# Reordered start-up of the first layer: adaLN strips, parameter transpose, a split first projection load and PE filler matmuls

A Trainium2 kernel in raw Bass, reviewed for correctness before it was run.

## The reference

~~~python
import math
import jax, jax.numpy as jnp
from jax import lax
import numpy as np
D_MODEL = 1024
BATCH = 1
SEQ = 256
DEPTH = 2
D_MIX = D_MODEL
D_ATTN = D_MIX // 2
D_CONV = D_MIX - D_ATTN
N_HEADS = 4
QK_NOPE = 128
QK_ROPE = 64
V_HEAD = D_ATTN // N_HEADS
Q_LORA = 256
KV_LORA = 128
CONV_WIDTH = 3
D_IN = Q_LORA + KV_LORA + QK_ROPE + 3 * D_CONV
ROPE_BASE = 10000.0
Q_BLOCK = 128
D_FF = 2816
N_EXPERTS = 8
TOP_K = 2
D_FF_EXPERT = 3584
N_DENSE = (DEPTH + 1) // 2
N_MOE = DEPTH // 2
RMS_EPS = 1e-6
LN_EPS = 1e-5
DEEPNORM_ALPHA = (2 * DEPTH) ** 0.25
DEEPNORM_BETA = (8 * DEPTH) ** -0.25
ADA_INIT_SCALE = 0.1
kernel_name = "hybrid_mla_shortconv_moe_deepnorm_adaln"
def rms_norm(x, g):
    xf = x.astype(jnp.float32)
    y = xf * lax.rsqrt(jnp.mean(xf * xf, axis=-1, keepdims=True) + RMS_EPS)
    return (y * g.astype(jnp.float32)).astype(x.dtype)
def layer_norm(x, g, b):
    xf = x.astype(jnp.float32)
    mu = jnp.mean(xf, axis=-1, keepdims=True)
    var = jnp.mean(jnp.square(xf - mu), axis=-1, keepdims=True)
    y = (xf - mu) * lax.rsqrt(var + LN_EPS) * g.astype(jnp.float32) + b.astype(jnp.float32)
    return y.astype(x.dtype)
def rope_angles(positions):
    inv_freq = ROPE_BASE ** (-jnp.arange(0, QK_ROPE, 2, dtype=jnp.float32) / QK_ROPE)
    ang = positions.astype(jnp.float32)[..., None] * inv_freq
    return jnp.cos(ang), jnp.sin(ang)
def apply_rope(x, cos, sin):
    half = x.shape[-1] // 2
    x1 = x[..., :half].astype(jnp.float32)
    x2 = x[..., half:].astype(jnp.float32)
    y = jnp.concatenate([x1 * cos - x2 * sin, x2 * cos + x1 * sin], axis=-1)
    return y.astype(x.dtype)
def causal_mla_attention(q_nope, q_rope, k_nope, k_rope, v):
    b, s, h, _ = q_nope.shape
    nb = s // Q_BLOCK
    scale = (QK_NOPE + QK_ROPE) ** -0.5
    qn = q_nope.reshape(b, nb, Q_BLOCK, h, QK_NOPE).transpose(1, 0, 2, 3, 4)
    qr = q_rope.reshape(b, nb, Q_BLOCK, h, QK_ROPE).transpose(1, 0, 2, 3, 4)
    key_pos = jnp.arange(s)
    def one_block(args):
        qn_b, qr_b, i = args
        sc = (jnp.einsum('bqhd,bkhd->bhqk', qn_b, k_nope)
              + jnp.einsum('bqhr,bkr->bhqk', qr_b, k_rope)).astype(jnp.float32) * scale
        q_pos = i * Q_BLOCK + jnp.arange(Q_BLOCK)
        mask = key_pos[None, :] <= q_pos[:, None]
        sc = jnp.where(mask[None, None], sc, jnp.finfo(jnp.float32).min)
        p = jax.nn.softmax(sc, axis=-1).astype(v.dtype)
        return jnp.einsum('bhqk,bkhd->bqhd', p, v)
    out = lax.map(one_block, (qn, qr, jnp.arange(nb)))
    return out.transpose(1, 0, 2, 3, 4).reshape(b, s, h * V_HEAD)
def causal_short_conv(u, w):
    s = u.shape[1]
    up = jnp.pad(u, ((0, 0), (CONV_WIDTH - 1, 0), (0, 0)))
    return sum(w[j] * up[:, j:j + s] for j in range(CONV_WIDTH))
def hybrid_mixer(h, cos, sin, w_in, q_norm_g, kv_norm_g, w_uq, w_ukv, conv_w, mix_norm_g, w_o):
    b, s, _ = h.shape
    z = h @ w_in
    o1 = Q_LORA
    o2 = o1 + KV_LORA
    o3 = o2 + QK_ROPE
    o4 = o3 + D_CONV
    o5 = o4 + D_CONV
    c_q, c_kv, k_rope = z[..., :o1], z[..., o1:o2], z[..., o2:o3]
    gate_b, gate_c, u = z[..., o3:o4], z[..., o4:o5], z[..., o5:]
    q = (rms_norm(c_q, q_norm_g) @ w_uq).reshape(b, s, N_HEADS, QK_NOPE + QK_ROPE)
    kv = (rms_norm(c_kv, kv_norm_g) @ w_ukv).reshape(b, s, N_HEADS, QK_NOPE + V_HEAD)
    q_nope, q_rope = q[..., :QK_NOPE], q[..., QK_NOPE:]
    k_nope, v = kv[..., :QK_NOPE], kv[..., QK_NOPE:]
    q_rope = apply_rope(q_rope, cos[:, :, None, :], sin[:, :, None, :])
    k_rope = apply_rope(k_rope, cos, sin)
    attn = causal_mla_attention(q_nope, q_rope, k_nope, k_rope, v)
    conv = gate_b * causal_short_conv(gate_c * u, conv_w)
    y = jnp.concatenate([rms_norm(attn, mix_norm_g[:D_ATTN]),
                         rms_norm(conv, mix_norm_g[D_ATTN:])], axis=-1)
    return y @ w_o
def swiglu(h, wg, wu, wd):
    return (jax.nn.silu(h @ wg) * (h @ wu)) @ wd
def top2_moe(h, router_w, router_b, wg, wu, wd):
    b, s, d = h.shape
    t = h.reshape(b * s, d)
    logits = (t @ router_w).astype(jnp.float32) + router_b.astype(jnp.float32)
    top_v, top_i = lax.top_k(logits, TOP_K)
    gates = jax.nn.softmax(top_v, axis=-1)
    combine = jnp.sum(jax.nn.one_hot(top_i, N_EXPERTS, dtype=jnp.float32) * gates[..., None], axis=1)
    combine = combine.astype(h.dtype)
    out = jnp.zeros_like(t)
    for e in range(N_EXPERTS):
        out = out + combine[:, e:e + 1] * swiglu(t, wg[e], wu[e], wd[e])
    return out.reshape(b, s, d)
def setup_inputs(seed: int = 0) -> dict:
    key = jax.random.key(seed)
    ks = iter(jax.random.split(key, 32))
    nrm = lambda shape, std: jax.random.normal(next(ks), shape, jnp.float32) * std
    gain = lambda shape: 1.0 + nrm(shape, 0.01)
    L = DEPTH
    x = nrm((BATCH, SEQ, D_MODEL), 1.0)
    c = nrm((BATCH, D_MODEL), 1.0)
    positions = (jnp.arange(SEQ, dtype=jnp.int32)[None, :]
                 + jax.random.randint(next(ks), (BATCH, 1), 0, 1024, dtype=jnp.int32))
    b_ada = nrm((L, 6, D_MODEL), 0.01)
    b_ada = b_ada.at[:, 2].add(1.0).at[:, 5].add(1.0).reshape(L, 6 * D_MODEL)
    return {
        "x": x,
        "c": c,
        "positions": positions,
        "w_in": nrm((L, D_MODEL, D_IN), D_MODEL ** -0.5),
        "q_norm_g": gain((L, Q_LORA)),
        "kv_norm_g": gain((L, KV_LORA)),
        "w_uq": nrm((L, Q_LORA, N_HEADS * (QK_NOPE + QK_ROPE)), Q_LORA ** -0.5),
        "w_ukv": nrm((L, KV_LORA, N_HEADS * (QK_NOPE + V_HEAD)), KV_LORA ** -0.5),
        "conv_w": nrm((L, CONV_WIDTH, D_CONV), CONV_WIDTH ** -0.5),
        "mix_norm_g": gain((L, D_MIX)),
        "w_o": nrm((L, D_MIX, D_MODEL), D_MIX ** -0.5 * DEEPNORM_BETA),
        "w_ada": nrm((L, D_MODEL, 6 * D_MODEL), D_MODEL ** -0.5 * ADA_INIT_SCALE),
        "b_ada": b_ada,
        "ln1_g": gain((L, D_MODEL)),
        "ln1_b": nrm((L, D_MODEL), 0.01),
        "ln2_g": gain((L, D_MODEL)),
        "ln2_b": nrm((L, D_MODEL), 0.01),
        "ffn_w_gate": nrm((N_DENSE, D_MODEL, D_FF), D_MODEL ** -0.5),
        "ffn_w_up": nrm((N_DENSE, D_MODEL, D_FF), D_MODEL ** -0.5),
        "ffn_w_down": nrm((N_DENSE, D_FF, D_MODEL), D_FF ** -0.5 * DEEPNORM_BETA),
        "moe_router_w": nrm((N_MOE, D_MODEL, N_EXPERTS), D_MODEL ** -0.5),
        "moe_router_b": nrm((N_MOE, N_EXPERTS), 0.01),
        "moe_w_gate": nrm((N_MOE, N_EXPERTS, D_MODEL, D_FF_EXPERT), D_MODEL ** -0.5),
        "moe_w_up": nrm((N_MOE, N_EXPERTS, D_MODEL, D_FF_EXPERT), D_MODEL ** -0.5),
        "moe_w_down": nrm((N_MOE, N_EXPERTS, D_FF_EXPERT, D_MODEL), D_FF_EXPERT ** -0.5 * DEEPNORM_BETA),
    }
def reference(x, c, positions, w_in, q_norm_g, kv_norm_g, w_uq, w_ukv, conv_w, mix_norm_g, w_o,
              w_ada, b_ada, ln1_g, ln1_b, ln2_g, ln2_b, ffn_w_gate, ffn_w_up, ffn_w_down,
              moe_router_w, moe_router_b, moe_w_gate, moe_w_up, moe_w_down):
    cos, sin = rope_angles(positions)
    c_act = jax.nn.silu(c)
    for l in range(DEPTH):
        mod = (c_act @ w_ada[l] + b_ada[l])[:, None, :]
        shift1, scale1, gate1, shift2, scale2, gate2 = jnp.split(mod, 6, axis=-1)
        h = x * (1 + scale1) + shift1
        y = hybrid_mixer(h, cos, sin, w_in[l], q_norm_g[l], kv_norm_g[l], w_uq[l], w_ukv[l],
                         conv_w[l], mix_norm_g[l], w_o[l])
        x = layer_norm(DEEPNORM_ALPHA * x + gate1 * y, ln1_g[l], ln1_b[l])
        h = x * (1 + scale2) + shift2
        if l % 2 == 0:
            i = l // 2
            f = swiglu(h, ffn_w_gate[i], ffn_w_up[i], ffn_w_down[i])
        else:
            i = l // 2
            f = top2_moe(h, moe_router_w[i], moe_router_b[i], moe_w_gate[i], moe_w_up[i], moe_w_down[i])
        x = layer_norm(DEEPNORM_ALPHA * x + gate2 * f, ln2_g[l], ln2_b[l])
    return x
_drawn_inputs = setup_inputs
def setup_inputs(seed=0):
    import zlib
    import numpy as np
    out = dict(_drawn_inputs(seed))
    spreads = {}
    factors = {'q_norm_g': 6.894,
     'kv_norm_g': 8.0,
     'mix_norm_g': 8.0,
     'ln1_g': 2.713,
     'ln2_g': 3.415,
     'moe_router_b': 31.567,
     'ln2_b': 2.863}
    for name, (base, spread) in spreads.items():
        noise = np.random.default_rng([zlib.crc32(name.encode()), seed]).standard_normal(out[name].shape)
        drawn = base * np.exp(spread * noise) if base else spread * noise
        out[name] = __import__('jax').numpy.asarray(drawn.astype(out[name].dtype))
    for name, factor in factors.items():
        out[name] = (out[name] * factor).astype(out[name].dtype)
    return out
~~~

## The kernel before

This version passed the check below.

Parts that the change does not touch are left out, as marked.

~~~python
from contextlib import ExitStack
import numpy as np
import concourse.bass as bass
from concourse import mybir
F32 = mybir.dt.float32
F32R = mybir.dt.float32r
I32 = mybir.dt.int32
ALU = mybir.AluOpType
ACT = mybir.ActivationFunctionType
AX_X = mybir.AxisListType.X
P = 128
D = 1024
KC = D // P
T = 256
TT = T // P
L = 2
HEADS, NOPE, ROPE, VH = 4, 128, 64, 128
HALF = ROPE // 2
Q_LORA, KV_LORA = 256, 128
ZA = Q_LORA + KV_LORA + ROPE
D_CONV = 512
CC = D_CONV // P
FF = 2816
FF_STEPS = FF // 256
E = 8
FE = 3584
E_STEPS = FE // 512
OVER = 3
ITEMS = E + OVER
SCALE = float(NOPE + ROPE) ** -0.5
ALPHA = float((2 * L) ** 0.25)
RMS_EPS, LN_EPS = 1e-6, 1e-5
MASKED = -1e30
ROPE_BASE = 10000.0
TWO_PI = 2.0 * np.pi
RING = 7
SLOT = 4096
RING_PAD = 224
HALF_PAD = 128
UNIT = 1024
SRING = 4
ERING = 6
HEAD = 6
SCATTER_BANKS = ((5, 6), (7, 2))
GATE_BANKS = (0, 7)
FF_UNITS = 6 * (FF_STEPS - 1) + 2
E_UNITS = 12 * E_STEPS
E_LOADS = 3 * E_STEPS
TURNED_AT = (55, 58)
SMALL = (("q_norm_g", Q_LORA // P), ("kv_norm_g", KV_LORA // P), ("mix_norm_g", KC), ("conv_w", 3 * CC),
         ("ln1_g", KC), ("ln1_b", KC), ("ln2_g", KC), ("ln2_b", KC))
PRM_AT = {name: L * sum(rows for _, rows in SMALL[:n]) for n, (name, _) in enumerate(SMALL)}
PRM = L * sum(rows for _, rows in SMALL)
PRM_LOADS = len(SMALL)
VECS = 6
GATES = (2, 5)
BANK7 = [("ada", 0, 0, 0), "params", ("ada", 0, 1, 0)]
PE_ROWS = (1, 2, 3)
BANK7 += [("ada", 0, 2, 0), ("ada", 0, 2, 1), ("ada", 0, 3, 0), ("ssq_conv", 0), ("ada", 0, 4, 0), ("ssq_attn", 0)]
BANK7 += [("ada", 0, 5, 0), ("ada", 0, 5, 1), ("ada", 1, 0, 0), ("ada", 1, 0, 1), ("ada", 1, 1, 0), ("ada", 1, 1, 1)]
BANK7 += [("ada", 1, 2, 0), ("ada", 1, 2, 1), ("ada", 1, 3, 0), ("ada", 1, 3, 1), ("ada", 1, 4, 0)]
TURNED = ((1, 0), (1, 1), (1, 3))
BANK7 += [("ssq_conv", 1), ("ada", 1, 5, 0), ("ada", 1, 5, 1), ("ssq_attn", 1)]
ADA_ORDER = [("ada", l, n) for l in range(L) for n in range(2 * VECS)]
FF_ADA = [("ada", 0, 10), ("ada", 0, 11)] + [("ada", 1, n) for n in range(FF_STEPS - 2)]
EARLY = 4
MIX_UNITS = 12
MRING = 3
MIX_ADA = (((5, 6), (7,), (8, 9)), ((), (9, 10), (11,)))
def split2pi():
    parts, rest = [], TWO_PI
    for bits in (8, 9, 9):
        scale = 2.0 ** (bits - 1 - np.floor(np.log2(abs(rest))))
        part = float(np.floor(rest * scale) / scale)
        parts.append(part)
        rest -= part
# ... lines 77 to 82 left out
def trunk(nc, a, out):
    with ExitStack() as ctx:
        def sb(name, shape, dt=F32, stack=ctx):
            return stack.enter_context(nc.sbuf_tensor(name, shape, dt))
        sems = {}
        def sem(name):
            sems[name] = ctx.enter_context(nc.semaphore(name))
            return sems[name]
        ps = ctx.enter_context(nc.psum_tensor("ps", [P, 8, 512], F32))
# ... lines 92 to 182 left out
        xn_rows = nc.dram_tensor("xn_rows", [T, D], F32, kind="Internal").ap()
        y_rows = nc.dram_tensor("y_rows", [(E - 1) * P, D], F32, kind="Internal").ap()
# ... lines 185 to 230 left out
        slot_rows = att_tmp
        y_first, y_second = (x_sb[:, 0, :], slot_rows[:, :]), (gate1[:, :], ada_bias[:, :])
        y_gated, spare = gate1, gate1
        f_hi = [w_hi[:, k, :] for k in range(SRING)]
        f_hi += [hx_lo0[:, :, :].rearrange("p c t -> p (c t)"), hx_hi1[:, :, :].rearrange("p c t -> p (c t)")]
        e_hi = [w_hi[:, k, :] for k in range(SRING)]
        e_hi += [hx_lo0[:, :, :].rearrange("p c t -> p (c t)"), e_hi5[:, :]]
        xg_hi, xg_lo, xg = h_hi[:, :, 0:P], h_lo[:, :, 0:P], h_t[:, :, 0:P]
        slot_full = [sem(f"slot_full{k}") for k in range(RING)]
        half_full = [sem(f"half_full{k}") for k in range(EARLY)]
        ada_set, ada_summed = sem("ada_set"), sem("ada_summed")
        c_loaded, pos_loaded, bias_loaded = sem("c_loaded"), sem("pos_loaded"), sem("bias_loaded")
        bias_zero, ident_ready = sem("bias_zero"), sem("ident_ready")
        unit_hi, unit_lo, unit_used = sem("unit_hi"), sem("unit_lo"), sem("unit_used")
        prm_loaded, x_loaded, ln_loaded, rt_loaded = (sem("prm_loaded"), sem("x_loaded"), sem("ln_loaded"),
                                                      sem("rt_loaded"))
        const_order, consts = sem("const_order"), sem("consts")
        dve_order, act_order = sem("dve_order"), sem("act_order")
        bank7_full, bank7_free = sem("bank7_full"), sem("bank7_free")
# ... lines 250 to 288 left out
        def strip_src(l, n):
            vec, kh = n // 2, n % 2
            return a["w_ada"][l][kh * 512:(kh + 1) * 512, vec * D:(vec + 1) * D].rearrange("(c p) n -> p c n", p=P)
        def win_src(l, lo, hi):
            return a["w_in"][l][:, lo:hi].rearrange("(c p) n -> p c n", p=P)
        loads = []
        def load_ada(l, n):
            k = ADA_ORDER.index(("ada", l, n))
            src, parts = strip_src(l, n), 2 if k < EARLY else 1
            loads.append((("ada", l, n), [(q * SLOT // parts, (q + 1) * SLOT // parts, 4 // parts,
                                           src[:, q * 4 // parts:(q + 1) * 4 // parts, :]) for q in range(parts)],
                          (bank7_full, BANK7.index(("ada", l, n // 2, 0)) + 1) if k < EARLY else (ada_summed, k + 1)))
        def load_pe(name, parts, released):
            loads.append((name, parts, released))
        for n in range(4):
            load_ada(0, n)
        for l in range(L):
            z0 = ZA
            load_pe(("wa", l), [(0, KC * ZA, KC, win_src(l, 0, ZA))], (za_mm, TT * (l + 1)))
            load_pe(("wb", l), [(0, SLOT, KC, win_src(l, z0, z0 + D_CONV))], (mix_used, MIX_UNITS * l + 4))
            load_pe(("wc", l), [(0, SLOT, KC, win_src(l, z0 + D_CONV, z0 + 2 * D_CONV))], (mix_used, MIX_UNITS * l + 8))
            for n in ((4,) if l == 0 else ()) + MIX_ADA[l][0]:
                load_ada(l, n)
            load_pe(("wu", l), [(0, SLOT, KC, win_src(l, z0 + 2 * D_CONV, z0 + 3 * D_CONV))], (mix_used, MIX_UNITS * l + 12))
            for n in MIX_ADA[l][1]:
                load_ada(l, n)
            load_pe(("qkv", l), [(0, 2 * 768, 2, a["w_uq"][l].rearrange("(c p) n -> p c n", p=P)),
                                 (2 * 768, 2 * 768 + 1024, 1, a["w_ukv"][l].rearrange("(c p) n -> p c n", p=P))], (v_mm, l + 1))
# ... lines 317 to 332 left out
                    if s >= 1:
                        rows = slice((s - 1) * 256, s * 256)
                        end = ff_first_unit(s) + 6 if s < FF_STEPS else FF_UNITS
                        loads.append((("dn", s - 1), [
                            (0, 2048, 2, a["ffn_w_down"][0][rows, :].rearrange("(c p) n -> p c n", p=P))],
                            (unit_used, end)))
        place_of, full_at = {}, {}
        filled = [0] * RING
        for n, (name, parts, _) in enumerate(loads):
            filled[n % RING] += 16 * (1 if n < EARLY else len(parts))
            place_of[name] = n % RING
            full_at[name] = filled[n % RING]
        L0 = len(loads)
        def slot_of(name):
            return raw[place_of[name]][:, :]
        def low_of(name):
            return low[place_of[name]][:, :]
        def wait_load(eng, name):
            eng.wait_ge(slot_full[place_of[name]], full_at[name])
        def moe_slot(m):
            return (L0 + m) % RING
# ... lines 354 to 364 left out
        XT_BANK = ((0, 2), (2, 5), (0, 2), (0, 2))
        ACT_C, DVE_C = (0, 1, 2, 3), (4, 5, 6, 7)
# ... lines 367 to 372 left out
        def mix_weight(l, n):
            return (("wb", "wc", "wu")[n // 4], l), (n % 4) * UNIT, MIX_UNITS * l + n
        def ada_parts(l, vec):
            return 2 if vec in GATES or (l, vec) in TURNED else 1
        def bank7(use):
            return BANK7.index(use)
        def prm_col(l, name, k=0, n=1):
# ... lines 380 to 383 left out
        def _(sp):
            sp.dma_start(c_col[:, :], a["c"].rearrange("a (k p) -> p (a k)", p=P),
                         allow_slow_non_contiguous=True).then_inc(c_loaded, 16)
            for n, (name, parts, _) in enumerate(loads):
                if n >= RING:
                    s, value = loads[n - RING][2]
                    sp.wait_ge(s, value)
                for lo, hi, chunks, src in parts:
                    dst = raw[n % RING][:, lo:hi].rearrange("p (c n) -> p c n", c=chunks)
                    sp.dma_start(dst, src).then_inc(half_full[n] if n < EARLY and lo == 0 else slot_full[n % RING], 16)
                if name == ("ada", 0, 3):
                    for t in range(TT):
                        sp.dma_start(x_sb[:, t, :], a["x"][0, t * P:(t + 1) * P, :]).then_inc(x_loaded, 16)
            def expert_loads(i, e, first, store):
                for m, (kind, j) in enumerate(e_loads):
                    if store and m == RING:
                        sp.wait_ge(y_ready, 2 * i)
                        sp.dma_start(y_rows.rearrange("(e p) d -> e p d", p=P)[bass.ds(e - 1, 1), :, :].rearrange("a p d -> p (a d)"),
                                     y_out[:, :]).then_inc(rows_stored, 16)
                    if first and m < RING:
                        s, value = loads[L0 + m - RING][2]
                        sp.wait_ge(s, value)
                    else:
                        sp.wait_ge(unit_used, i * E_UNITS + (FF_UNITS + 4 * (m - RING + 1)))
                    if kind == "d":
                        src = a["moe_w_down"][0][bass.ds(e, 1), j * 512:(j + 1) * 512, :]
# ... lines 410 to 414 left out
                    dst = raw[k][:, :].rearrange("p (c n) -> p c n", c=4 if kind == "d" else KC)
                    sp.dma_start(dst, src).then_inc(slot_full[k], 16)
            expert_loads(0, 0, True, False)
            with sp.Fori(1, E) as e:
                expert_loads(e, e, False, True)
            sp.wait_ge(plan_ready, 1)
            n_items = sp.value_load(plan_i[0:1, 0:1], min_val=E, max_val=ITEMS)
            def overflow(r):
# ... lines 423 to 428 left out
            for t in range(TT):
                for half in range(2):
                    cols = slice(half * 512, (half + 1) * 512)
                    sp.wait_ge(x_ready, TT * (2 * L - 1) + 2 * t + half + 1)
                    sp.dma_start(out[0, t * P:(t + 1) * P, cols], x_out[:, t, cols]).then_inc(out_done, 16)
            sp.wait_ge(out_done, 16 * 2 * TT)
        @block.gpsimd
        def _(pool):
            pool.memset(ident[:, :], 0.0).then_inc(const_order, 1)
            pool.memset(ada_bias[:, :], 0.0).then_inc(bias_zero, 1)
            pool.wait_ge(const_order, 1)
# ... lines 440 to 468 left out
        def _(act):
            count = [0]
            def link(ins):
                count[0] += 1
                ins.then_inc(act_order, 1)
                act.wait_ge(act_order, count[0])
            def ada_init(k):
                if k >= 2:
                    act.wait_ge(bank7_full, bank7(("ada", (k - 2) // VECS, (k - 2) % VECS,
                                                   ada_parts((k - 2) // VECS, (k - 2) % VECS) - 1)) + 1)
                if (k // VECS, k % VECS) in TURNED and k % VECS == 1:
                    act.activation(ada_acc[:, k % 2, :], ada_bias[:, :], ACT.Identity, scale=ident[:, k:k + 1],
                                   bias=ident[:, k:k + 1]).then_inc(ada_set, 1)
                else:
                    act.activation(ada_acc[:, k % 2, :], ada_bias[:, :], ACT.Copy, scale=ident[:, k:k + 1]).then_inc(ada_set, 1)
            def drain_ada(l, vec, part=0):
                use = bank7(("ada", l, vec, part))
                act.wait_ge(bank7_full, use + 1)
                if vec in GATES:
                    act.activation((gate1 if vec == 2 else gate2)[:, part * 512:(part + 1) * 512], ps[:, 7, :],
                                   ACT.Copy).then_inc(bank7_free, 1)
                elif (l, vec) in TURNED:
                    row = {0: 0, 1: 1, 3: 2}[vec]
                    for c in range(4):
                        block = ps[:, 7, c * P:(c + 1) * P]
                        e = act.activation(block, block, ACT.Copy, accum_out=modc[:, l, row, 4 * part + c:4 * part + c + 1])
                    e.then_inc(bank7_free, 1)
                else:
                    row = {0: 0, 1: 1, 3: 2, 4: 3}[vec]
                    one = vec in (1, 4)
                    act.activation(modc[:, l, row, :], ps[:, 7, 0:KC], ACT.Identity,
                                   bias=ones[:, 0:1] if one else eps[:, 2:3]).then_inc(bank7_free, 1)
                k = l * VECS + vec
                if part == ada_parts(l, vec) - 1 and k + 2 < L * VECS:
                    ada_init(k + 2)
            def modulate(v, l, row, last, t):
                if v == 0:
                    act.wait_ge(bank7_free, bank7(last) + 1)
                    shift, scale = modc[:, l, row, :], modc[:, l, row + 1, :]
                else:
                    act.wait_ge(fold_ready, v)
                    shift, scale = modf[:, v, 0, :], modf[:, v, 1, :]
                tok = slice(t * P, (t + 1) * P)
# ... lines 512 to 518 left out
            def ln_rows(k):
                if k >= 1:
                    act.wait_ge(x_ready, TT * k)
                for dst, src in ((ln_g, a[f"ln{k % 2 + 1}_g"]), (ln_b, a[f"ln{k % 2 + 1}_b"])):
                    act.dma_start(dst[:, :], src[k // 2:k // 2 + 1, :].to_broadcast([P, D])).then_inc(ln_loaded, 16)
            act.wait_ge(bias_zero, 1)
            act.dma_start(ada_bias[0:L * VECS, :], a["b_ada"].rearrange("l (v n) -> (l v) n", n=D)).then_inc(bias_loaded, 16)
            act.dma_start(pos_i[:, :], a["positions"][0].rearrange("(t p) -> p t", p=P),
                          allow_slow_non_contiguous=True).then_inc(pos_loaded, 16)
            act.wait_ge(c_loaded, 16)
            act.activation(c_act[:, :], c_col[:, :], ACT.Silu).then_inc(c_ready, 1)
            act.wait_ge(ident_ready, 1)
            act.wait_ge(bias_loaded, 16)
            ada_init(0)
            ada_init(1)
            for name, rows in SMALL:
                src = a[name].rearrange("l j (k p) -> (l j k) p" if name == "conv_w" else "l (k p) -> (l k) p", p=P)
                act.dma_start(prm_rows[PRM_AT[name]:PRM_AT[name] + L * rows, :], src).then_inc(prm_loaded, 16)
            act.dma_start(router_w[:, :, :], a["moe_router_w"][0].rearrange("(c p) e -> p c e", p=P)).then_inc(rt_loaded, 16)
            act.dma_start(router_b[:, :], a["moe_router_b"]).then_inc(rt_loaded, 16)
            act.wait_ge(consts, 1)
            drain_ada(0, 0)
            act.wait_ge(bank7_full, bank7("params") + 1)
            act.activation(prm[:, :], ps[:, 7, 0:PRM], ACT.Copy).then_inc(bank7_free, 1)
            drain_ada(0, 1)
            def mixer(l):
                if l == 0:
                    modulate(0, 0, 0, ("ada", 0, 1, 0), 0)
                    modulate(0, 0, 0, ("ada", 0, 1, 0), 1)
                else:
                    layer_std(1, 0)
                    modulate(2, 1, 0, None, 0)
                    layer_std(1, 1)
                    modulate(2, 1, 0, None, 1)
                def unit(n):
# ... lines 554 to 556 left out
                    if n >= MRING:
                        act.wait_ge(mix_used, g - MRING + 1)
                    act.activation(w_mix[:, n % MRING, :], slot_of(name)[:, at:at + UNIT], ACT.Copy).then_inc(mix_hi, 1)
                def halve(b):
                    if b == 0:
                        act.wait_ge(ht_ready, HT[2 * l] + (8 if l == 0 else 12))
                    else:
                        act.wait_ge(ht2_ready, HT2[2 * l] + (8 if l == 0 else 4))
                    act.activation(hx_hi[b][:, :, :], h_t[:, 4 * b:4 * b + 4, :], ACT.Copy).then_inc(hx_hi_ready, 1)
                halve(0)
                unit(0)
                unit(1)
                halve(1)
                if l == 0:
                    act.wait_ge(angles, 1)
                    act.activation(trig[:, :, :, :], ang[:, :, :, :], ACT.Sin).then_inc(trig_ready, 1)
                unit(2)
                for t in range(TT):
                    act.wait_ge(za_mm, TT * l + t + 1)
                    act.activation(gb_t[:, 2 * t, 0:Q_LORA], ps[:, 4 + t, 0:Q_LORA], ACT.Square,
                                   accum_out=ssq[:, 0, t:t + 1])
                    act.activation(gb_t[:, 2 * t + 1, 0:KV_LORA], ps[:, 4 + t, Q_LORA:Q_LORA + KV_LORA], ACT.Square,
                                   accum_out=ssq[:, 1, t:t + 1]).then_inc(ssq_ready, 1)
                act.wait_ge(ssq_ready, TT * (l + 1))
# ... lines 581 to 585 left out
                act.activation(gb_t[:, :, :].rearrange("p c t -> p (c t)"), ps[:, 0:2, :].rearrange("p b n -> p (b n)"),
                               ACT.Copy).then_inc(gb_ready, 1)
                for n in range(6, 9):
                    unit(n)
                act.wait_ge(mix_used, MIX_UNITS * l + 8)
                act.activation(gc_t[:, :, :].rearrange("p c t -> p (c t)"), ps[:, 2:4, :].rearrange("p b n -> p (b n)"),
                               ACT.Copy).then_inc(gc_ready, 1)
                unit(9)
                unit(10)
# ... lines 595 to 597 left out
                act.activation(ckv_t[:, :], ps[:, 5, 0:T], ACT.Copy, scale=prm_col(l, "kv_norm_g"))
                act.activation(kr_t[:, :, :].rearrange("p a t -> p (a t)"), ps[:, 6, :], ACT.Copy).then_inc(znt_ready, 1)
                unit(11)
                ln_rows(2 * l)
# ... lines 602 to 606 left out
                act.activation(qn_t[:, :, :].rearrange("p c t -> p (c t)"), ps[:, 2:4, :].rearrange("p b n -> p (b n)"),
                               ACT.Copy).then_inc(qn_ready, 1)
                if l == 0:
                    drain_ada(0, 2, 1)
                act.wait_ge(v_mm, l + 1)
                act.activation(v_sb[:, :, :], ps[:, 0:2, :], ACT.Copy).then_inc(v_ready, 1)
                if l == 0:
                    drain_ada(0, 3)
                act.wait_ge(conv_ready, l + 1)
                act.activation(sq[:, :, :], cv[:, :, :], ACT.Square).then_inc(conv_sq, 1)
                act.wait_ge(bank7_full, bank7(("ssq_conv", l)) + 1)
                act.activation(gstd[:, 0, :], ps[:, 7, 0:TT], ACT.Sqrt, scale=1.0 / D_CONV,
                               bias=eps[:, 0:1]).then_inc(bank7_free, 1)
                for t in range(TT):
                    act.wait_ge(max_ready, TT * l + t + 1)
# ... lines 622 to 639 left out
                act.wait_ge(pt_mm, 3 * l + 1)
                act.activation(p_t0[:, :, 0:P], ps[:, 0, :].rearrange("p (h q) -> p h q", h=HEADS), ACT.Copy).then_inc(pt_ready, 1)
                act.wait_ge(pt_mm, 3 * l + 3)
                act.activation(p_t1[:, :, :], ps[:, 3, :].rearrange("p (h q) -> p h q", h=HEADS), ACT.Copy).then_inc(pt_ready, 1)
                if l == 1:
                    drain_ada(1, 5, 1)
                act.wait_ge(attn_mm, l + 1)
                act.activation(sq[:, 0:2, :], ps[:, 2, :].rearrange("p (h q) -> p h q", h=2), ACT.Square)
                act.activation(sq[:, 2:4, :], ps[:, 4, :].rearrange("p (h q) -> p h q", h=2), ACT.Square).then_inc(attn_sq, 1)
                act.wait_ge(bank7_full, bank7(("ssq_attn", l)) + 1)
                act.activation(gstd[:, 1, :], ps[:, 7, 0:TT], ACT.Sqrt, scale=1.0 / 512,
                               bias=eps[:, 0:1]).then_inc(bank7_free, 1)
            mixer(0)
            def ff_silu(s):
# ... lines 654 to 659 left out
            def ff_hid(s):
                act.wait_ge(hid_done, s + 1)
                if s >= 1:
                    act.wait_ge(unit_used, ff_first_unit(s + 1))
                act.activation(hid_hi[:, :].rearrange("p (f n) -> p f n", f=4), hid, ACT.Copy).then_inc(hid_hi_ready, 1)
            def ff_unit(name, lo, u):
                if lo == 0:
                    wait_load(act, name)
                if u >= ERING:
                    act.wait_ge(unit_used, u - ERING + 1)
                act.activation(f_hi[u % ERING], slot_of(name)[:, lo:lo + UNIT], ACT.Copy).then_inc(unit_hi, 1)
            def drain_ff_ada(i):
                l, n = FF_ADA[i][1:]
# ... lines 673 to 679 left out
            act.wait_ge(ht_ready, HT[1] + 12)
            act.activation(h_hi[:, 0:4, :], h_t[:, 0:4, :], ACT.Copy).then_inc(h_hi_ready, 1)
            act.wait_ge(ht2_ready, HT2[1] + 4)
            act.activation(h_hi[:, 4:8, :], h_t[:, 4:8, :], ACT.Copy).then_inc(h_hi_ready, 1)
            for k in range(4):
                ff_unit(("gu", 1), k * UNIT, k)
# ... lines 686 to 814 left out
            act.wait_ge(sum_ready, 1)
            act.activation(meanvar[:, 1, 0:1], meanvar[:, 1, 0:1], ACT.Copy, scale=-1.0 / D).then_inc(mean_ready, 1)
            act.wait_ge(mean_ready, 1)
            layer_std(3, 0)
# ... lines 819 to 823 left out
        def _(dve):
            count = [0]
            def link(ins):
                count[0] += 1
                ins.then_inc(dve_order, 1)
                dve.wait_ge(dve_order, count[0])
            def ada_part(l, n, first, last):
                k, name, kh = ADA_ORDER.index(("ada", l, n)), ("ada", l, n), n % 2
                w = slot_of(name).rearrange("p (c n) -> p c n", c=4)
                acc = ada_acc[:, (k // 2) % 2, :]
                for c in range(first, last):
                    if c == 0:
                        if k < EARLY:
                            dve.wait_ge(half_full[k], 16)
                        else:
                            wait_load(dve, name)
                        if kh == 0:
                            dve.wait_ge(ada_set, k // 2 + 1)
                        else:
                            dve.wait_ge(ada_summed, k)
                    if c == 2 and k < EARLY:
                        wait_load(dve, name)
# ... lines 846 to 850 left out
                    else:
                        ins.then_inc(ada_summed, 1)
            def ada(l, n):
                ada_part(l, n, 0, 4)
            def modulate(v, l, row, last, t):
                if v == 0:
                    dve.wait_ge(bank7_free, bank7(last) + 1)
                    shift, scale = modc[:, l, row, :], modc[:, l, row + 1, :]
                else:
# ... lines 860 to 865 left out
            def fold(v):
                l, row, name = v // 2, 2 * (v % 2), ("ln1", "ln2")[(v - 1) % 2]
                vec = (1, 4)[v % 2]
                dve.wait_ge(bank7_free, bank7(("ada", l, vec, ada_parts(l, vec) - 1)) + 1)
                scale = modc[:, l, row + 1, :]
                dve.tensor_tensor(modf[:, v, 1, :], prm_col((v - 1) // 2, name + "_g", 0, KC), scale, ALU.mult)
# ... lines 872 to 888 left out
            dve.wait_ge(consts, 1)
            dve.wait_ge(c_ready, 1)
            for n in range(4):
                ada(0, n)
            def residual(k, t):
# ... lines 894 to 896 left out
                if k == 2:
                    link(dve.scalar_tensor_tensor(dst, yv[:, t, :], ALPHA, ln_g[:, :], ALU.mult, ALU.mult))
                    dve.scalar_tensor_tensor(dst, ln_b[:, :], ALPHA, dst, ALU.mult, ALU.add).then_inc(x_ready, 1)
                else:
                    link(dve.tensor_tensor(dst, yv[:, t, :], ln_g[:, :], ALU.mult))
                    dve.tensor_tensor(dst, dst, ln_b[:, :], ALU.add).then_inc(x_ready, 1)
            def angle_table():
                dve.wait_ge(pos_loaded, 16)
# ... lines 905 to 927 left out
            def mixer(l, behind):
# ... lines 929 to 931 left out
                def unit(n):
                    name, at, g = mix_weight(l, n)
                    dve.wait_ge(mix_hi, g + 1)
                    dve.tensor_tensor(low_of(name)[:, at:at + UNIT], slot_of(name)[:, at:at + UNIT],
                                      w_mix[:, n % MRING, :].bitcast(F32), ALU.subtract).then_inc(mix_lo, 1)
                def halve(b):
                    dve.wait_ge(hx_hi_ready, 2 * l + b + 1)
                    dve.tensor_tensor(hx_lo[b][:, :, :], h_t[:, 4 * b:4 * b + 4, :], hx_hi[b][:, :, :].bitcast(F32),
                                      ALU.subtract).then_inc(hx_lo_ready, 1)
                if l == 0:
                    angle_table()
                halve(0)
                unit(0)
                unit(1)
                halve(1)
                unit(2)
                dve.wait_ge(rms_ready, l + 1)
                link(dve.reciprocal(rrms[:, :, :], rms[:, :, :]))
                for t in range(TT):
                    dve.tensor_scalar(zn[:, t, 0:Q_LORA], ps[:, 4 + t, 0:Q_LORA], rrms[:, 0, t:t + 1], None, ALU.mult)
                    dve.tensor_scalar(zn[:, t, Q_LORA:], ps[:, 4 + t, Q_LORA:Q_LORA + KV_LORA],
# ... lines 953 to 1016 left out
                dve.tensor_scalar(nmx[:, 1, :], mx[:, 1, :], -SCALE, None, ALU.mult).then_inc(max_ready, 1)
                dve.wait_ge(bank7_free, bank7(("ssq_conv", l)) + 1)
                dve.reciprocal(grr[:, 0, :], gstd[:, 0, :]).then_inc(grr_ready, 1)
                for t in range(TT):
# ... lines 1021 to 1035 left out
                if l >= 1:
                    dve.wait_ge(x_ready, TT * 2 * l)
                dve.wait_ge(bank7_free, bank7(("ada", l, 2, 1)) + 1)
                for t in range(TT):
                    link(dve.tensor_tensor(yv[:, t, :], yv[:, t, :], gate1[:, :], ALU.mult))
                    link(dve.scalar_tensor_tensor(yv[:, t, :], x_sb[:, t, :], ALPHA, yv[:, t, :], ALU.mult, ALU.add))
                dve.wait_ge(bank7_free, bank7(("ssq_attn", l)) + 1)
                link(dve.reciprocal(grr[:, 1, :], gstd[:, 1, :]))
                def gated(t, half, cols):
# ... lines 1045 to 1055 left out
                modulate(2 * l + 1, l, 2, None, 1)
            def ff_unit(name, lo, u):
                dve.wait_ge(unit_hi, u + 1)
                dve.tensor_tensor(low_of(name)[:, lo:lo + UNIT], slot_of(name)[:, lo:lo + UNIT],
# ... lines 1060 to 1340 left out
            n_items = dve.value_load(plan_i[0:1, 0:1], min_val=E, max_val=ITEMS)
            dve.wait_ge(bank7_free, len(BANK7))
            item(E - 1, True, False)
            def overflow(r):
# ... lines 1345 to 1379 left out
        def _(pe):
            def use_bank7(use):
                k = bank7(use)
                if k >= 1:
                    pe.wait_ge(bank7_free, k)
            def ada(l, vec, part=0):
                k = l * VECS + vec
                use_bank7(("ada", l, vec, part))
                acc = ada_acc[:, k % 2, :]
                if 2 * k < EARLY:
                    pe.wait_ge(c_ready, 1)
                    rows = [n for n in (2 * vec, 2 * vec + 1) if n in PE_ROWS]
                    for n in rows:
                        wait_load(pe, ("ada", l, n))
                        w = slot_of(("ada", l, n))[:, 3 * D:4 * D]
                        for c in range(KC):
                            pe.matmul(ps[:, 7, c:c + 1], w[:, c * P:(c + 1) * P], c_act[:, 4 * (n % 2) + 3:4 * (n % 2) + 4],
                                      start=(n == rows[0] and c == 0), stop=False, skip_group_check=True)
                    pe.wait_ge(ada_summed, 2 * (k + 1))
                    for c in range(KC):
                        m = pe.matmul(ps[:, 7, c:c + 1], acc[:, c * P:(c + 1) * P], ones[:, 0:1],
                                      start=False, stop=True, skip_group_check=True)
                    m.then_inc(bank7_full, 1)
                    return
                pe.wait_ge(ada_summed, 2 * (k + 1))
                if (l, vec) in TURNED:
                    for c in range(4):
                        at = (4 * part + c) * P
                        m = pe.transpose(ps[:, 7, c * P:(c + 1) * P], acc[:, at:at + P], ident[:, :])
                elif vec in GATES:
                    m = pe.matmul(ps[:, 7, :], ones[:, :], acc[:, part * 512:(part + 1) * 512], start=True, stop=True)
                else:
                    for c in range(KC):
                        m = pe.matmul(ps[:, 7, c:c + 1], acc[:, c * P:(c + 1) * P], ones[:, 0:1], start=True, stop=True)
                m.then_inc(bank7_full, 1)
            def warm(n, bank, l):
                pe.wait_ge(bank7_free, bank7(("ada", l, 2, 0)) + 1)
                for _ in range(n):
                    pe.matmul(ps[:, bank, :], ident[:, :], gate1[:, 0:512], start=True, stop=True)
            def turn_input(v, t):
                x = yv if v >= 1 else x_sb
                if v >= 1:
                    pe.wait_ge(xn_ready, TT * (v - 1) + t + 1)
                else:
                    pe.wait_ge(x_loaded, 16 * TT)
                for c in range(KC):
                    o = (c % 4) * P
                    pe.transpose(ps[:, XT_BANK[v][t] + c // 4, o:o + P], x[:, t, c * P:(c + 1) * P], ident[:, :]).then_inc(xt_mm, 1)
            pe.wait_ge(consts, 1)
            pe.wait_ge(ident_ready, 1)
            wait_load(pe, ("ada", 0, 0))
            for _ in range(5):
                pe.matmul(ps[:, 4, :], ident[:, :], slot_of(("ada", 0, 0))[:, 0:512], start=True, stop=True)
            ada(0, 0)
            use_bank7("params")
            pe.wait_ge(prm_loaded, 16 * PRM_LOADS)
            pe.transpose(ps[:, 7, 0:PRM], prm_rows[:, :], ident[0:PRM, 0:PRM]).then_inc(bank7_full, 1)
            wait_load(pe, ("ada", 0, 2))
            for _ in range(3):
                pe.matmul(ps[:, 4, :], ident[:, :], slot_of(("ada", 0, 2))[:, 0:512], start=True, stop=True)
            ada(0, 1)
            turn_input(0, 0)
            turn_input(0, 1)
            def three(o, x_hi, x_lo, hi, lo, first, last):
                pe.matmul(o, x_lo, hi, start=first, stop=False, skip_group_check=True)
                pe.matmul(o, x_hi, lo, start=False, stop=False, skip_group_check=True)
                return pe.matmul(o, x_hi, hi, start=False, stop=last, skip_group_check=True)
            def mixer(l):
                if l >= 1:
                    warm(2, 2, 1)
                    turn_input(2, 0)
                wait_load(pe, ("wa", l))
                wa = slot_of(("wa", l))[:, 0:KC * ZA].rearrange("p (c n) -> p c n", c=KC)
                order = ((0, 4, 1, 5, 2, 6, 3, 7), range(KC))[l]
                for t in range(TT):
                    for n, c in enumerate(order):
                        if l == 1 and t == 0 and n == 6:
                            turn_input(2, 1)
                        pe.wait_ge(*chunk_ready(2 * l, t, c))
                        m = pe.matmul(ps[:, 4 + t, 0:ZA], h_t[:, c, t * P:(t + 1) * P], wa[:, c, :],
                                      start=(n == 0), stop=(n == KC - 1))
                    m.then_inc(za_mm, 1)
                def channels(first, bank):
                    for k in range(4):
                        name, at, g = mix_weight(l, first + k)
# ... lines 1465 to 1539 left out
                for t in range(TT):
                    for c in range(CC):
                        m = pe.matmul(ps[:, 7, t:t + 1], sq[:, c, t * P:(t + 1) * P], ones[:, 0:1],
                                      start=(c == 0), stop=(c == CC - 1))
                m.then_inc(bank7_full, 1)
                pe.wait_ge(conv_scaled, l + 1)
                pe.wait_ge(v_ready, l + 1)
# ... lines 1547 to 1807 left out
_INS = ['x', 'c', 'positions', 'w_in', 'q_norm_g', 'kv_norm_g', 'w_uq', 'w_ukv', 'conv_w', 'mix_norm_g', 'w_o',
        'w_ada', 'b_ada', 'ln1_g', 'ln1_b', 'ln2_g', 'ln2_b', 'ffn_w_gate', 'ffn_w_up', 'ffn_w_down',
        'moe_router_w', 'moe_router_b', 'moe_w_gate', 'moe_w_up', 'moe_w_down']
def kernel(**inputs):
# ... lines 1812 to 1817 left out
    for name in _INS:
        v = _np.ascontiguousarray(inputs[name])
        arrays[f"in_{name}_dram"] = v
        args[name] = nc.dram_tensor(f"in_{name}_dram", v.shape, _mybir.dt.from_np(v.dtype), kind="ExternalInput").ap()
    out = nc.dram_tensor("out_0_dram", (1, T, D), _mybir.dt.float32, kind="ExternalOutput").ap()
# ... lines 1823 to 1826 left out
~~~

## The change

The change shortens the path from kernel start to the first projection of layer 0. The parameter transpose leaves the critical path: bank 7 now serves both early adaLN vectors first, and ACT drains the parameters after the first `halve`. The `("wa", 0)` load is split in two so that the projection can begin on chunks 0 to 3. The early adaLN matmuls are spelled out per strip, with result-free `unread` matmuls between them to keep the tensor engine busy.

~~~diff
--- before.py
+++ after.py
@@ -53,9 +53,9 @@
 PRM = L * sum(rows for _, rows in SMALL)
 PRM_LOADS = len(SMALL)
 VECS = 6
 GATES = (2, 5)
-BANK7 = [("ada", 0, 0, 0), "params", ("ada", 0, 1, 0)]
+BANK7 = [("ada", 0, 0, 0), ("ada", 0, 1, 0), "params"]
 PE_ROWS = (1, 2, 3)
 BANK7 += [("ada", 0, 2, 0), ("ada", 0, 2, 1), ("ada", 0, 3, 0), ("ssq_conv", 0), ("ada", 0, 4, 0), ("ssq_attn", 0)]
 BANK7 += [("ada", 0, 5, 0), ("ada", 0, 5, 1), ("ada", 1, 0, 0), ("ada", 1, 0, 1), ("ada", 1, 1, 0), ("ada", 1, 1, 1)]
 BANK7 += [("ada", 1, 2, 0), ("ada", 1, 2, 1), ("ada", 1, 3, 0), ("ada", 1, 3, 1), ("ada", 1, 4, 0)]
@@ -63,8 +63,9 @@
 BANK7 += [("ssq_conv", 1), ("ada", 1, 5, 0), ("ada", 1, 5, 1), ("ssq_attn", 1)]
 ADA_ORDER = [("ada", l, n) for l in range(L) for n in range(2 * VECS)]
 FF_ADA = [("ada", 0, 10), ("ada", 0, 11)] + [("ada", 1, n) for n in range(FF_STEPS - 2)]
 EARLY = 4
+HALVED = EARLY + 1
 MIX_UNITS = 12
 MRING = 3
 MIX_ADA = (((5, 6), (7,), (8, 9)), ((), (9, 10), (11,)))
 def split2pi():
@@ -236,9 +237,9 @@
         e_hi = [w_hi[:, k, :] for k in range(SRING)]
         e_hi += [hx_lo0[:, :, :].rearrange("p c t -> p (c t)"), e_hi5[:, :]]
         xg_hi, xg_lo, xg = h_hi[:, :, 0:P], h_lo[:, :, 0:P], h_t[:, :, 0:P]
         slot_full = [sem(f"slot_full{k}") for k in range(RING)]
-        half_full = [sem(f"half_full{k}") for k in range(EARLY)]
+        half_full = [sem(f"half_full{k}") for k in range(HALVED)]
         ada_set, ada_summed = sem("ada_set"), sem("ada_summed")
         c_loaded, pos_loaded, bias_loaded = sem("c_loaded"), sem("pos_loaded"), sem("bias_loaded")
         bias_zero, ident_ready = sem("bias_zero"), sem("ident_ready")
         unit_hi, unit_lo, unit_used = sem("unit_hi"), sem("unit_lo"), sem("unit_used")
@@ -303,9 +304,13 @@
         for n in range(4):
             load_ada(0, n)
         for l in range(L):
             z0 = ZA
-            load_pe(("wa", l), [(0, KC * ZA, KC, win_src(l, 0, ZA))], (za_mm, TT * (l + 1)))
+            if l == 0:
+                load_pe(("wa", l), [(h * 4 * ZA, (h + 1) * 4 * ZA, 4, win_src(l, 0, ZA)[:, 4 * h:4 * h + 4, :]) for h in range(2)],
+                        (za_mm, TT * (l + 1)))
+            else:
+                load_pe(("wa", l), [(0, KC * ZA, KC, win_src(l, 0, ZA))], (za_mm, TT * (l + 1)))
             load_pe(("wb", l), [(0, SLOT, KC, win_src(l, z0, z0 + D_CONV))], (mix_used, MIX_UNITS * l + 4))
             load_pe(("wc", l), [(0, SLOT, KC, win_src(l, z0 + D_CONV, z0 + 2 * D_CONV))], (mix_used, MIX_UNITS * l + 8))
             for n in ((4,) if l == 0 else ()) + MIX_ADA[l][0]:
                 load_ada(l, n)
@@ -338,9 +343,9 @@
                             (unit_used, end)))
         place_of, full_at = {}, {}
         filled = [0] * RING
         for n, (name, parts, _) in enumerate(loads):
-            filled[n % RING] += 16 * (1 if n < EARLY else len(parts))
+            filled[n % RING] += 16 * (1 if n < HALVED else len(parts))
             place_of[name] = n % RING
             full_at[name] = filled[n % RING]
         L0 = len(loads)
         def slot_of(name):
@@ -389,9 +394,9 @@
                     s, value = loads[n - RING][2]
                     sp.wait_ge(s, value)
                 for lo, hi, chunks, src in parts:
                     dst = raw[n % RING][:, lo:hi].rearrange("p (c n) -> p c n", c=chunks)
-                    sp.dma_start(dst, src).then_inc(half_full[n] if n < EARLY and lo == 0 else slot_full[n % RING], 16)
+                    sp.dma_start(dst, src).then_inc(half_full[n] if n < HALVED and lo == 0 else slot_full[n % RING], 16)
                 if name == ("ada", 0, 3):
                     for t in range(TT):
                         sp.dma_start(x_sb[:, t, :], a["x"][0, t * P:(t + 1) * P, :]).then_inc(x_loaded, 16)
             def expert_loads(i, e, first, store):
@@ -480,9 +485,9 @@
                     act.activation(ada_acc[:, k % 2, :], ada_bias[:, :], ACT.Identity, scale=ident[:, k:k + 1],
                                    bias=ident[:, k:k + 1]).then_inc(ada_set, 1)
                 else:
                     act.activation(ada_acc[:, k % 2, :], ada_bias[:, :], ACT.Copy, scale=ident[:, k:k + 1]).then_inc(ada_set, 1)
-            def drain_ada(l, vec, part=0):
+            def drain_ada(l, vec, part=0, init=True):
                 use = bank7(("ada", l, vec, part))
                 act.wait_ge(bank7_full, use + 1)
                 if vec in GATES:
                     act.activation((gate1 if vec == 2 else gate2)[:, part * 512:(part + 1) * 512], ps[:, 7, :],
@@ -498,9 +503,9 @@
                     one = vec in (1, 4)
                     act.activation(modc[:, l, row, :], ps[:, 7, 0:KC], ACT.Identity,
                                    bias=ones[:, 0:1] if one else eps[:, 2:3]).then_inc(bank7_free, 1)
                 k = l * VECS + vec
-                if part == ada_parts(l, vec) - 1 and k + 2 < L * VECS:
+                if init and part == ada_parts(l, vec) - 1 and k + 2 < L * VECS:
                     ada_init(k + 2)
             def modulate(v, l, row, last, t):
                 if v == 0:
                     act.wait_ge(bank7_free, bank7(last) + 1)
@@ -537,11 +542,9 @@
             act.dma_start(router_w[:, :, :], a["moe_router_w"][0].rearrange("(c p) e -> p c e", p=P)).then_inc(rt_loaded, 16)
             act.dma_start(router_b[:, :], a["moe_router_b"]).then_inc(rt_loaded, 16)
             act.wait_ge(consts, 1)
             drain_ada(0, 0)
-            act.wait_ge(bank7_full, bank7("params") + 1)
-            act.activation(prm[:, :], ps[:, 7, 0:PRM], ACT.Copy).then_inc(bank7_free, 1)
-            drain_ada(0, 1)
+            drain_ada(0, 1, init=False)
             def mixer(l):
                 if l == 0:
                     modulate(0, 0, 0, ("ada", 0, 1, 0), 0)
                     modulate(0, 0, 0, ("ada", 0, 1, 0), 1)
@@ -563,12 +566,16 @@
                     else:
                         act.wait_ge(ht2_ready, HT2[2 * l] + (8 if l == 0 else 4))
                     act.activation(hx_hi[b][:, :, :], h_t[:, 4 * b:4 * b + 4, :], ACT.Copy).then_inc(hx_hi_ready, 1)
                 halve(0)
+                if l == 0:
+                    act.wait_ge(bank7_full, bank7("params") + 1)
+                    act.activation(prm[:, :], ps[:, 7, 0:PRM], ACT.Copy).then_inc(bank7_free, 1)
                 unit(0)
                 unit(1)
                 halve(1)
                 if l == 0:
+                    ada_init(3)
                     act.wait_ge(angles, 1)
                     act.activation(trig[:, :, :, :], ang[:, :, :, :], ACT.Sin).then_inc(trig_ready, 1)
                 unit(2)
                 for t in range(TT):
@@ -937,11 +944,11 @@
                 def halve(b):
                     dve.wait_ge(hx_hi_ready, 2 * l + b + 1)
                     dve.tensor_tensor(hx_lo[b][:, :, :], h_t[:, 4 * b:4 * b + 4, :], hx_hi[b][:, :, :].bitcast(F32),
                                       ALU.subtract).then_inc(hx_lo_ready, 1)
+                halve(0)
                 if l == 0:
                     angle_table()
-                halve(0)
                 unit(0)
                 unit(1)
                 halve(1)
                 unit(2)
@@ -1385,23 +1392,8 @@
             def ada(l, vec, part=0):
                 k = l * VECS + vec
                 use_bank7(("ada", l, vec, part))
                 acc = ada_acc[:, k % 2, :]
-                if 2 * k < EARLY:
-                    pe.wait_ge(c_ready, 1)
-                    rows = [n for n in (2 * vec, 2 * vec + 1) if n in PE_ROWS]
-                    for n in rows:
-                        wait_load(pe, ("ada", l, n))
-                        w = slot_of(("ada", l, n))[:, 3 * D:4 * D]
-                        for c in range(KC):
-                            pe.matmul(ps[:, 7, c:c + 1], w[:, c * P:(c + 1) * P], c_act[:, 4 * (n % 2) + 3:4 * (n % 2) + 4],
-                                      start=(n == rows[0] and c == 0), stop=False, skip_group_check=True)
-                    pe.wait_ge(ada_summed, 2 * (k + 1))
-                    for c in range(KC):
-                        m = pe.matmul(ps[:, 7, c:c + 1], acc[:, c * P:(c + 1) * P], ones[:, 0:1],
-                                      start=False, stop=True, skip_group_check=True)
-                    m.then_inc(bank7_full, 1)
-                    return
                 pe.wait_ge(ada_summed, 2 * (k + 1))
                 if (l, vec) in TURNED:
                     for c in range(4):
                         at = (4 * part + c) * P
@@ -1411,8 +1403,23 @@
                 else:
                     for c in range(KC):
                         m = pe.matmul(ps[:, 7, c:c + 1], acc[:, c * P:(c + 1) * P], ones[:, 0:1], start=True, stop=True)
                 m.then_inc(bank7_full, 1)
+            def early_rows(n, first):
+                wait_load(pe, ("ada", 0, n))
+                w = slot_of(("ada", 0, n))[:, 3 * D:4 * D]
+                for c in range(KC):
+                    pe.matmul(ps[:, 7, c:c + 1], w[:, c * P:(c + 1) * P], c_act[:, 4 * (n % 2) + 3:4 * (n % 2) + 4],
+                              start=(first and c == 0), stop=False, skip_group_check=True)
+            def early_sums(vec):
+                pe.wait_ge(ada_summed, 2 * (vec + 1))
+                for c in range(KC):
+                    m = pe.matmul(ps[:, 7, c:c + 1], ada_acc[:, vec, c * P:(c + 1) * P], ones[:, 0:1],
+                                  start=False, stop=True, skip_group_check=True)
+                m.then_inc(bank7_full, 1)
+            def unread(n, strip):
+                for _ in range(n):
+                    pe.matmul(ps[:, 4, :], ident[:, :], slot_of(("ada", 0, strip))[:, 0:512], start=True, stop=True)
             def warm(n, bank, l):
                 pe.wait_ge(bank7_free, bank7(("ada", l, 2, 0)) + 1)
                 for _ in range(n):
                     pe.matmul(ps[:, bank, :], ident[:, :], gate1[:, 0:512], start=True, stop=True)
@@ -1427,33 +1434,41 @@
                     pe.transpose(ps[:, XT_BANK[v][t] + c // 4, o:o + P], x[:, t, c * P:(c + 1) * P], ident[:, :]).then_inc(xt_mm, 1)
             pe.wait_ge(consts, 1)
             pe.wait_ge(ident_ready, 1)
             wait_load(pe, ("ada", 0, 0))
-            for _ in range(5):
-                pe.matmul(ps[:, 4, :], ident[:, :], slot_of(("ada", 0, 0))[:, 0:512], start=True, stop=True)
-            ada(0, 0)
+            unread(5, 0)
+            pe.wait_ge(c_ready, 1)
+            early_rows(1, True)
+            early_sums(0)
+            unread(2, 0)
+            use_bank7(("ada", 0, 1, 0))
+            early_rows(2, True)
+            unread(1, 2)
+            early_rows(3, False)
+            unread(1, 2)
+            early_sums(1)
+            turn_input(0, 0)
+            turn_input(0, 1)
             use_bank7("params")
             pe.wait_ge(prm_loaded, 16 * PRM_LOADS)
             pe.transpose(ps[:, 7, 0:PRM], prm_rows[:, :], ident[0:PRM, 0:PRM]).then_inc(bank7_full, 1)
-            wait_load(pe, ("ada", 0, 2))
-            for _ in range(3):
-                pe.matmul(ps[:, 4, :], ident[:, :], slot_of(("ada", 0, 2))[:, 0:512], start=True, stop=True)
-            ada(0, 1)
-            turn_input(0, 0)
-            turn_input(0, 1)
             def three(o, x_hi, x_lo, hi, lo, first, last):
                 pe.matmul(o, x_lo, hi, start=first, stop=False, skip_group_check=True)
                 pe.matmul(o, x_hi, lo, start=False, stop=False, skip_group_check=True)
                 return pe.matmul(o, x_hi, hi, start=False, stop=last, skip_group_check=True)
             def mixer(l):
                 if l >= 1:
                     warm(2, 2, 1)
                     turn_input(2, 0)
-                wait_load(pe, ("wa", l))
+                if l == 0:
+                    pe.wait_ge(half_full[EARLY], 16)
+                else:
+                    wait_load(pe, ("wa", l))
                 wa = slot_of(("wa", l))[:, 0:KC * ZA].rearrange("p (c n) -> p c n", c=KC)
-                order = ((0, 4, 1, 5, 2, 6, 3, 7), range(KC))[l]
-                for t in range(TT):
-                    for n, c in enumerate(order):
+                for t in range(TT):
+                    for n, c in enumerate(range(KC)):
+                        if l == 0 and t == 0 and c == KC // 2:
+                            wait_load(pe, ("wa", l))
                         if l == 1 and t == 0 and n == 6:
                             turn_input(2, 1)
                         pe.wait_ge(*chunk_ready(2 * l, t, c))
                         m = pe.matmul(ps[:, 4 + t, 0:ZA], h_t[:, c, t * P:(t + 1) * P], wa[:, c, :],
~~~

## The check

The check is the build for the chip, then a run in the instruction-level simulator with its race detector on. The run must end, and the outputs must be finite and agree with the reference within bounds. The ways it can end:

A. it passes
B. a data race: two accesses to the same memory (SBUF, PSUM or DRAM) that nothing orders, a PSUM bank conflict among them
C. a semaphore race: a wait that different increments can meet, or an increment or clear that is not ordered with a wait and can change what the wait sees
D. deadlock or hang: instructions wait on each other for ever, whether the build finds the cycle, the simulator stops, or the run times out
E. NaN or inf turns up in an output or on the way
F. wrong values: finite, but they differ from the reference by more than the check allows
G. a read of memory that was never written or still holds another tile's data, or an access out of bounds
H. the build refuses the kernel: no space, an operand or instruction that the hardware rules do not allow, or a check of the builder such as low-precision accumulation
I. the chip stops the program with an error

## The review, before the run

**Ring slots against the new filler matmuls (least trust).** `unread(n, strip)` reads `slot_of(("ada", 0, strip))[:, 0:512]` as the moving operand. For each call, the question is whether the slot is still held.

- Strip 0 is load 0, in `raw[0]`. Its release is `(bank7_full, BANK7.index(("ada", l, n // 2, 0)) + 1)`, which is `bank7_full >= 1`.
- The loads run ada 0 to 3, `wa`, `wb`, `wc`, then `("ada", 0, 4)` as load 7. Since 7 % 7 = 0, load 7 overwrites `raw[0][:, 0:4096]`. SP's only guard before it is `sp.wait_ge(s, value)` with that release; the `x_sb` loads between add no wait.
- `bank7_full` becomes 1 at the last matmul of `early_sums(0)`, through `m.then_inc(bank7_full, 1)`.
- PE then issues `unread(2, 0)`: two more reads of `raw[0]` after the increment that gives the slot away.

PE's next wait, `use_bank7(("ada", 0, 1, 0))`, comes after those reads, and SP never waits on it. The two reads and the DMA write are therefore unordered. The values land in bank 4 and are discarded, so results would not change, but the access pair is a write-after-read race.

Earlier DMAs queued ahead may delay the bytes. That is no ordering: the Trainium skill's DMA page gives the completion semaphore as the ordering a kernel has.

The other fillers are held. `unread(5, 0)` runs before `early_sums(0)`. Both `unread(1, 2)` calls run before `early_sums(1)`, and strip 2's release is now `bank7_full >= 2`. The old code kept all its fillers before the release too.

**Bank 7 counts.** PE uses 0, 1 and 2 wait for `bank7_free` of none, 1 and 2. ACT drains in the same order: `drain_ada(0, 0)`, `drain_ada(0, 1, init=False)`, then `prm`. `ada(0, 2, 0)` waits for 3, which the `prm` copy provides. `modulate` now waits for 2, which covers both `modc` rows. Safe.

**`prm` visibility.** `modulate` no longer implies that `prm` is written.
- DVE's visible `unit(0)` waits for `mix_hi`, raised by an ACT instruction issued after the copy, so later DVE reads are ordered.
- ACT's own reads follow `act.wait_ge(ssq_ready, TT * (l + 1))`, whose increments also come after the copy. The passing version already relies on a later increment covering earlier ACT work, as with the two `ssq` writes.

**`ada_init(3)`.** It moves after `halve(1)`. It waits for `bank7_full >= 2`, when `early_sums(1)` has read `ada_acc[:, 1]`. It remains the fourth `ada_set` increment, ahead of `ada_init(4)` in `drain_ada(0, 2, 1)`. Safe.

**Split `wa`.** Load 4 sends its first half to `half_full[4]` and its second to `slot_full[4]`. `filled` adds 16 for n < 5, so `full_at` is 16. PE waits for `half_full[EARLY]` before chunks 0 to 3 and `wait_load` before chunk 4 at t = 0. With `range(KC)` the chunk order matches. The bounds 0:1792 and 1792:3584 fit the slot. The release at `za_mm >= 2` follows both waits.

**Deadlock.** The parameter transpose needs `bank7_free >= 2`, which ACT raises without needing it. ACT's `prm` wait needs only PE's transposes of `x_sb` and the parameter transpose. DVE raises `angles` before it needs `mix_hi`, and ACT's `halve(1)` needs only DVE's earlier modulation. No cycle found.

**PSUM groups.** `early_rows(..., True)` starts at c = 0 and clears the bank's `has_written` bits. `early_sums` accumulates with `start=False`, as before. The fillers write bank 4, and `za` restarts that bank on the same engine.

**DVE swap.** `halve(0)` now precedes `angle_table`. This would matter if the table's scratch aliased `hx_lo[0]`, `hx_hi[0]` or `h_t`. Those lines are not shown, so a small doubt remains.

Chances: A 10, B 82, C 2, D 2, E 1, F 1, G 1, H 1, I 0.

Forecast: B

## The result

The version failed with a data race.

~~~text
RaceCondition: Single-core race (core 0)
WRITE(raw0) without proper synchronization with prior op READ(raw0) which is PE instruction #23, but this WRITE is only synchronized with PE instructions through #21. The current op is SDMA packets on HWDGE queue of SP (qSPDynamicHW) engines 0,1,2,3,4,5,6,7,8,9,10,11,12,13,14,15 (#15 on engine 0).
Prior Instruction I-5439 :  PE Matmult out=[dt.float32@ps_set+2048:[[4096, 128], [1, 512]]] in=[dt.float32@raw0_set:[[4096, 128], [1, 512]], dt.float32@ident_set:[[128, 128], [1, 128]]] start_tensor_calc=True stop_tensor_calc=True tile_size=(128, 128) tile_position=(0, 0) 
Current Instruction I-68 :  SP DMACopy wait:S[bank7_full]>=1 out=[dt.float32@raw0_set:[[4096, 128], [1024, 4], [1, 1024]]] in=[dt.float32@in_w_ada_dram_set+2048:[[6144, 128], [786432, 4], [1, 1024]]] queue=qSPDynamicHW mode=Copy oob_is_err=True cce_op=AluOpType.bypass single_packet=False ant_dge_precooked=True  update:S[slot_full0]+=16
~~~

## The repair

A later version passed the same check. Against the failing version:

~~~diff
--- before.py
+++ after.py
@@ -1433,19 +1433,20 @@
                     o = (c % 4) * P
                     pe.transpose(ps[:, XT_BANK[v][t] + c // 4, o:o + P], x[:, t, c * P:(c + 1) * P], ident[:, :]).then_inc(xt_mm, 1)
             pe.wait_ge(consts, 1)
             pe.wait_ge(ident_ready, 1)
             wait_load(pe, ("ada", 0, 0))
             unread(5, 0)
             pe.wait_ge(c_ready, 1)
             early_rows(1, True)
             early_sums(0)
-            unread(2, 0)
+            wait_load(pe, ("ada", 0, 2))
+            unread(2, 2)
             use_bank7(("ada", 0, 1, 0))
             early_rows(2, True)
             unread(1, 2)
             early_rows(3, False)
             unread(1, 2)
             early_sums(1)
             turn_input(0, 0)
             turn_input(0, 1)
             use_bank7("params")
~~~

## Why

**The fault.** A PE read of a ring slot was placed after the semaphore increment that hands the slot back to SP.

The lines are `early_sums(0)` followed by `unread(2, 0)`. `early_sums` ends with `m.then_inc(bank7_full, 1)`. `unread(n, strip)` reads `slot_of(("ada", 0, strip))[:, 0:512]`, which for strip 0 is the start of `raw[0]`.

**Who gives the slot away.** `load_ada` gives strip 0 the release `(bank7_full, BANK7.index(("ada", l, n // 2, 0)) + 1)`. With index 0 this is `bank7_full` at 1. Load 7 uses slot 7 % 7 = 0, and before it SP waits only for that release. The loads run `ada` 0 to 3, `wa`, `wb`, `wc`, so load 7 is `("ada", 0, 4)`.

The message names this load. It waits for `S[bank7_full]>=1`, writes `raw0` and adds 16 to `slot_full0`. Its source offset of 2048 is vector 2 times `D` = 1024, with no row offset, which is strip n = 4.

**The arithmetic on PE.** Counting matmuls from one:

- `unread(5, 0)`: 1 to 5.
- `early_rows(1, True)`: eight more, 6 to 13.
- `early_sums(0)`: eight more, 14 to 21, with the increment on 21.
- `unread(2, 0)`: 22 and 23.

The message says the write is synchronized with PE through #21 and that the read is #23, which agrees with this count. Its output offset of 2048 is 4 × 512, bank 4, where `unread` writes.

Reads 22 and 23 raise no semaphore. PE's next wait, `use_bank7(("ada", 0, 1, 0))`, holds back PE and not SP. Nothing therefore orders either read before the DMA write. Why the tool prints 23 and not 22 is not shown.

The version before had no such read. Its five fillers on strip 0 ran before `ada(0, 0)`, and its three on strip 2 ran before `ada(0, 1)`, so both sets preceded the increment that released their slot.

**The repair.** `unread(2, 0)` becomes `unread(2, 2)`. Strip 2 sits in `raw[2]`, and its release is `BANK7.index(("ada", 0, 1, 0)) + 1`, now 1 + 1 = 2. The second increment of `bank7_full` comes from the last matmul of `early_sums(1)`, which PE issues after these two reads. Matmuls finish in program order, so the release now covers them. This cures the ordering and does not hide it.

The added `wait_load(pe, ("ada", 0, 2))` does not order the read against the overwrite. It makes the new read wait for the second half of strip 2's load, which is what `wait_load` checks for an early strip. Before the repair PE first waited for that load inside `early_rows(2, True)`, after this point. It adds no cycle, because load 2 has n < `RING` and waits for nothing.

**What has nothing to do with it.** The new `BANK7` order, the split `wa` load, `HALVED`, the moved `prm` copy, `init=False` with `ada_init(3)`, and the swap of `halve(0)` with `angle_table` all stay as they were in the version that passes.

**Not settled.** The message shows missing order, not that the DMA really landed during the read. How wide the window is was not measured.

## On a chip

Probably only the checker objects: the late reads cannot alter what the DMA writes, and their products go to bank 4, which no line shown reads before the projection restarts it with `start=(n == 0)` over its `ZA` columns. This rests on the code shown; no chip run is shown. The same ordering mistake with a matmul whose result is used could give wrong numbers.

## The review in hindsight

The forecast was right, and so was the place. The deciding step was to put the release beside the program order: "PE then issues `unread(2, 0)`: two more reads of `raw[0]` after the increment that gives the slot away." It found load 7 by 7 % 7 = 0, read SP's only guard as `bank7_full >= 1`, and saw that PE's later wait does not hold SP. It also refused to count the DMAs queued ahead as an ordering. The tool's message shows the same slot, the same load and the same guard.

Its one remaining doubt, a possible alias behind the swap of `halve(0)` and `angle_table`, is closed for this check, since the repaired version keeps the swap and passes.

One omission did not matter here. "The other fillers are held" looks only at when a slot is given away, not at when it is filled. `wait_load` on an early strip waits for `slot_full`, which the second half raises, while columns 0:512 lie in the first half and signal `half_full`. The version before has the same pattern and passes.

## What to carry to other kernels

When filler or warm-up work is inserted, treat each of its reads as a real reader of the buffer, even if the result is thrown away. For every buffer find the increment that releases it, and check that it comes after the last read has finished: in the reader's own order where a compute instruction of the reader raises it, as the matmul does here, or through a chain of waits where another engine raises it. A later wait on the reading engine does not hold back the engine that refills the buffer. Where the filler comes after the release, point it at a buffer whose release comes after the filler, and check that the load of the part it reads is waited for first.
